# A change to a kernel

A Trainium2 kernel in raw Bass. Each change is traced through the code before it is run; then its result is given, and at the end why.

## The inputs

From the reference program:

~~~python
D_MODEL = 1024
BATCH = 1
SEQ = 512
DEPTH = 2
GRID_W = 64
CTX_LEN = 256
HA = 4
DA = 64
HB = 8
NOPE_B = 64
ROPE_B = 32
V_B = 64
Q_RANK = 256
KV_RANK = 128
HC = 8
KVC = 2
G_C = HC // KVC
DC = 64
WINDOW = 128
BRANCH_W = 512
N_BRANCH = 3
Q_BLOCK = 128
D_FF = 2816
CONV_W = 3
ROPE_BASE = 10000.0
EPS = 1e-6
NEG_INF = -1e30
N_MOD = 6
MLA_SCALE = (NOPE_B + ROPE_B) ** -0.5
IN_WIDTHS = (HA * 2 * DA, HA * 2 * DA, HA * 2 * DA, Q_RANK, KV_RANK, ROPE_B, HC * DC, KVC * DC, KVC * DC)
IN_SPLITS = tuple(int(v) for v in np.cumsum(IN_WIDTHS)[:-1])
N_IN = int(sum(IN_WIDTHS))
MIX_WIDTH = D_MODEL
SSD_HEADS = 8
SSD_HEAD_DIM = 64
SSD_INNER = SSD_HEADS * SSD_HEAD_DIM
SSD_GROUPS = 2
SSD_STATE = 128
SSD_CONV = 4
SSD_CHUNK = 256
SSD_XBC = SSD_INNER + 2 * SSD_GROUPS * SSD_STATE
SC_HEADS = 4
SC_HEAD_DIM = 64
SC_WIDTH = SC_HEADS * SC_HEAD_DIM
SC_CONV = 3
NSA_HEADS = 4
NSA_HEAD_DIM = 64
NSA_WIDTH = NSA_HEADS * NSA_HEAD_DIM
NSA_KV = NSA_HEAD_DIM
CMP_BLOCK = 32
NEG = -1e30
def setup_inputs(seed=0):
    out = dict(first_inputs(seed))
    for name, value in second_inputs(seed + 1).items():
        if name != "x":
            out[name + "_2"] = value
    return out
def setup_inputs(seed=0):
    import zlib
    import numpy as np
    out = dict(_drawn_inputs(seed))
    spreads = {}
    factors = {'g_norm1': 8.0,
     'lam': 5.02,
     'g_diff': 8.0,
     'g_cq': 8.0,
     'g_ckv': 8.0,
     'sink': 8.0,
     'b_gate': 8.0,
     'g_norm2': 3.742,
     'conv_b': 3.916,
     'ssd_d_2': 5.028,
     'ssd_norm_w_2': 3.178,
     'cmp_k_pos_2': 64.0,
     'cmp_v_pos_2': 29.553,
     'ffn_norm_w_2': 3.112,
     'ffn_conv_b_2': 3.179,
     'final_norm_w_2': 8.738,
     'cmp_k_w1_2': 3.162,
     'cmp_k_w2_2': 3.18}
    for name, (base, spread) in spreads.items():
        noise = np.random.default_rng([zlib.crc32(name.encode()), seed]).standard_normal(out[name].shape)
        drawn = base * np.exp(spread * noise) if base else spread * noise
        out[name] = jnp.asarray(drawn.astype(out[name].dtype))
    for name, factor in factors.items():
        out[name] = (out[name] * factor).astype(out[name].dtype)
    return out
~~~

## The kernel

This version passes the check below. Parts that the changes do not touch are left out, as marked.

~~~python
from contextlib import ExitStack, nullcontext
import numpy as np
import concourse.bass as bass
from concourse import mybir
F32 = mybir.dt.float32
F32R = mybir.dt.float32r
ALU = mybir.AluOpType
ACT = mybir.ActivationFunctionType
AX = mybir.AxisListType
P = 128
D = 1024
KT = D // P
LAT, CTX = 512, 256
T = CTX + LAT
LATC, CTXC = (CTX, T), (0, CTX)
DEPTH = 2
EPS = 1e-6
NEG = -1e30
FF_TILES = 22
SLOT = 12 * P
SPLIT_SLOT = 11 * P
RING = 2
# ... lines 23 to 27 left out
        self.sem, self.base = sem, 0
# ... lines 29 to 38 left out
ADA_FIRST = 16
# ... lines 40 to 42 left out
class Scope:
# ... lines 44 to 46 left out
    def sbuf(self, name, *shape, dtype=F32):
        return self.ctx.enter_context(self.k.nc.sbuf_tensor(f"{name}_{self.number}", list(shape), dtype))
# ... lines 49 to 51 left out
        self.sources, self.small_at, self.tables_at = sources, small_at, tables_at
# ... lines 53 to 56 left out
        self.ring = with_ctx.sbuf("weight_ring", P, RING, SLOT)
        self.probs = with_ctx.sbuf("probs", P, 4, T)
# ... lines 59 to 67 left out
        self.psum = ctx.enter_context(nc.psum_tensor("banks", [P, 8, BANK], F32))
# ... lines 69 to 76 left out
        self.product_ready = signal("product_ready")
# ... lines 78 to 101 left out
        self.gates_ready = signal("gates_ready")
        self.gate_product = signal("gate_product")
# ... lines 104 to 111 left out
        self.high_ready = signal("high_ready")
        self.low_ready = signal("low_ready")
        self.gains_ready = signal("gains_ready")
        self.normed_ready = signal("normed_ready")
# ... lines 116 to 122 left out
        self.rounded_ready = signal("rounded_ready")
# ... lines 124 to 131 left out
        self.panel_landed = [ctx.enter_context(nc.semaphore(f"panel_landed_{s}")) for s in range(RING)]
# ... lines 133 to 135 left out
        at, width = self.tables_at[name]
        return self.tables[:, at:at + width]
    def vec(self, name):
        at, width = self.small_at[name]
        return self.small[:, at:at + width]
# ... lines 141 to 144 left out
    def load_panel(self, sp, n):
        if n < len(self.sources):
            array, index = self.sources[n]
            sp.dma_start(self.ring[:, n % RING, 0:array.shape[2]], array[index]).then_inc(
                self.panel_landed[n % RING], 16)
    def take_panels(self, count):
        n = self.next_panel
        self.next_panel += count
        return n
    def ends(self, **raised):
        for name, n in raised.items():
            self.signals[name].stage_ends(n)
# ... lines 157 to 161 left out
        def _(sp):
            for target, name in ((k.small[:, :], "small"), (k.cond, "cond"), (lams, "lam"),
                                 (k.basics[:, :, :], "basics")):
                sp.dma_start(target, k.inp[name]).then_inc(k.prep_loaded.sem, 16)
            sp.wait_ge(*k.prep_loaded(4 * 16))
            sp.dma_start(k.stream[:, :, :], k.inp["tokens"]).then_inc(k.tokens_loaded.sem, 16)
        @block.gpsimd
        def _(pool):
            for n in range(ADA_RING):
                pool.dma_start(k.ada_ring[:, n, :], k.ada_sources[n]).then_inc(k.ada_landed[n], 16)
# ... lines 172 to 200 left out
        def _(act):
            act.wait_ge(*k.prep_loaded(4 * 16))
            act.activation(k.cond, k.cond, ACT.Silu)
            act.wait_ge(*k.prep_vector(5))
            act.activation(k.scalars[:, 4:8], k.scalars[:, 0:4], ACT.Exp).then_inc(k.prep_scalar.sem, 1)
    k.ends(prep_loaded=64, prep_vector=12, prep_scalar=1, taps_added=16, hidden_ready=16,
           product_stored=16, gate_product=16)
# ... lines 208 to 213 left out
        at = D * (done % slots)
# ... lines 215 to 221 left out
    bias = k.vec(f"b_ada{l}")[:, a:b].unsqueeze(2).to_broadcast([P, b - a, streams])
# ... lines 223 to 225 left out
def load_modulations(k, pool, first, count, loaded=0):
    done = 0
    for n in range(first + loaded, first + count):
        at = n
# ... lines 230 to 234 left out
    at = 8 + 24 * which
# ... lines 236 to 238 left out
def norm(k, groups, dim, ranges, split=None, modulation=None, summed=False, ahead=0, block=None):
# ... lines 240 to 243 left out
    before = [sum(len(ranges_of[h]) for h in range(g)) for g in range(len(groups) + 1)]
# ... lines 245 to 253 left out
        def _(pool):
            subtract_ahead(k, pool, ahead)
# ... lines 256 to 291 left out
        def _(pe):
            n = 0
            for g, group in enumerate(() if summed else groups):
                if g >= 2:
                    pe.wait_ge(*k.deviation_ready(before[g - 1]))
                for i in range(len(group)):
                    pe.wait_ge(*k.squares_ready(n + 1))
                    for s, (a, b, _) in enumerate(ranges_of[g]):
                        last = pe.matmul(k.psum[:, sums(g, s), 0:b - a], k.table("ones"),
                                         k.probs[:, n % 2, a:b], start=(i == 0), stop=(i == len(group) - 1))
                    last.then_inc(k.squares_summed.sem, 1)
                    n += 1
# ... lines 304 to 330 left out
    k.ends(squares_ready=squares, squares_summed=squares, deviation_ready=before[-1],
           inverse_ready=before[-1], scaled_ready=tiles_before[-1],
           high_ready=len(flat) if split else 0, low_ready=len(flat) if split and not going_on else 0,
           normed_ready=len(flat) if going_on else 0,
           gains_ready=1 if modulation else 0)
def stream_norm(k, l, which, target, ranges, split=None, columns=(0, T), summed=False, ahead=0, block=None):
# ... lines 337 to 341 left out
def triple(stationary, moving):
    return [(stationary[0], moving[0]), (stationary[0], moving[1]), (stationary[1], moving[0])]
def split_tiles(k, block, sources, highs, lows):
    @block.scalar
    def _(act):
        split_ahead(k, act, 1)
        for source, high in zip(sources, highs):
            act.activation(high, source, ACT.Copy).then_inc(k.high_ready.sem, 1)
    @block.gpsimd
    def _(pool):
        subtract_ahead(k, pool, 1)
    @block.vector
    def _(dve):
        for n, (source, high, low) in enumerate(zip(sources, highs, lows)):
            dve.wait_ge(*k.high_ready(n + 2))
            dve.tensor_tensor(low, source, high.bitcast(F32), ALU.subtract).then_inc(k.normed_ready.sem, 1)
    k.ends(high_ready=len(sources), normed_ready=len(sources))
def split_high(k, act, n0, panel, width, busy):
    act.wait_ge(*k.landed(n0 + panel))
    if busy is not None:
        act.wait_ge(*busy)
    act.activation(k.splits[0][:, (n0 + panel) % RING, 0:width], k.slot(n0 + panel)[:, 0:width],
                   ACT.Copy).then_inc(k.high_ready.sem, 1)
def split_low(k, dve, n0, r, width, ready):
    s = (n0 + r) % RING
    dve.wait_ge(*ready)
    dve.tensor_tensor(k.splits[1][:, s, 0:width], k.ring[:, s, 0:width],
                      k.splits[0][:, s, 0:width].bitcast(F32), ALU.subtract).then_inc(k.low_ready.sem, 1)
# ... lines 370 to 379 left out
def split_parts(k, n0, r, at, width=P):
    s = (n0 + r) % RING
    return k.splits[0][:, s, at:at + width], k.splits[1][:, s, at:at + width]
# ... lines 383 to 385 left out
def project_inputs(k, l, context, mixed, highs, lows, keys, values, latents, window_keys, window_values):
    nc, ada = k.nc, ADA_FIRST if l == 0 else 0
    n0 = k.take_panels(VALUE_PANELS + TILE_JOBS)
# ... lines 389 to 406 left out
    with nc.Block() as block:
        @block.sync
        def _(sp):
            if ada:
                last = ada - 1
                sp.wait_ge(k.ada_landed[last % ADA_RING], 16 * (last // ADA_RING + 1))
                for n in range(RING):
                    k.load_panel(sp, n)
            for panel in range(VALUE_PANELS + TILE_JOBS):
                sp.wait_ge(*k.low_ready(panel + 1))
                k.load_panel(sp, n0 + panel + RING)
                if panel == VALUE_PANELS:
                    sp.dma_start(k.tables[:, :], k.inp["tables"]).then_inc(k.constants_loaded.sem, 16)
# ... lines 420 to 484 left out
        def _(pool):
            if ada:
                load_modulations(k, pool, 0, ada, ADA_RING)
            for q in ROTATED:
                i = q - ROPE_KEY
                pool.wait_ge(*stored(q))
                if i == 0:
                    pool.wait_ge(*k.constants_loaded(16))
                else:
                    pool.wait_ge(*k.roped(i))
                pool.tensor_tensor(k.probs[:, 0, 0:LAT], targets[q][:, CTX:T], k.table(f"cos_{table(q)}"),
                                   ALU.mult).then_inc(k.cosine_part.sem, 1)
        @block.scalar
        def _(act):
# ... lines 499 to 532 left out
            for c in range(KT):
                for s, (a, b) in enumerate(columns):
                    act.wait_ge(*k.scaled_ready(2 * c + s + 1))
                    act.activation(highs[:, c, a:b], scaled(c)[:, a:b], ACT.Identity,
                                   bias=k.mods[:, l, c, s:s + 1]).then_inc(k.rounded_ready.sem, 1)
# ... lines 538 to 646 left out
    k.ends(constants_loaded=16, squares_ready=KT + 3, squares_summed=KT + 2, deviation_ready=2 + latent_sums,
           inverse_ready=2 + latent_sums, scaled_ready=2 * KT + 2 * len(queried) + 2, rounded_ready=2 * KT,
           normed_ready=2 * KT, gains_ready=1, high_ready=jobs, low_ready=jobs, product_ready=jobs,
# ... lines 650 to 652 left out
        k.ends(modulated=k.rows_done, tokens_loaded=16)
def project_latents(k, l, context, mixed, keys, values, latents, rope_queries, squares):
    nc = k.nc
    n0 = k.take_panels(2)
# ... lines 657 to 671 left out
        def _(sp):
            sp.wait_ge(*k.product_ready(6))
            k.load_panel(sp, n0 + RING)
            sp.wait_ge(*k.cosine_part(2))
            sp.wait_ge(*k.sine_part(2))
            sp.dma_start(k.tables[:, 0:5 * P], k.inp["near"]).then_inc(k.constants_loaded.sem, 16)
            sp.wait_ge(*k.product_ready(TILES + TOKENS))
            k.load_panel(sp, n0 + 1 + RING)
            sp.wait_ge(*k.constants_loaded(16))
# ... lines 681 to 733 left out
        def _(pool):
            for m in range(2):
                pool.wait_ge(*k.product_stored(m + 1))
                pool.tensor_tensor(scratch[:, 2 * m, 0:LAT], rope_queries[:, m, CTX:T], k.table("cos_32"),
                                   ALU.mult).then_inc(k.cosine_part.sem, 1)
        @block.scalar
        def _(act):
            act.activation(inverse[:, :], squares[:, :], ACT.Sqrt, bias=k.scalars[:, 12:13],
                           scale=1.0 / P).then_inc(k.deviation_ready.sem, 1)
            for q, (_, _, job_columns, target) in enumerate(jobs):
                act.wait_ge(*k.product_ready(q + 1))
                for s, (a, b) in enumerate(job_columns):
                    last = act.activation(target[:, a:b], bank(q, s), ACT.Copy, scale=96 ** -0.5 if q < 6 else 1.0)
                last.then_inc(k.product_stored.sem, 1)
            for t in range(TOKENS):
                q = TILES + t
                act.wait_ge(*k.product_ready(q + 1))
                act.activation(values[:, t, :], k.psum[:, 2 * (q % 2), :], ACT.Copy).then_inc(k.product_stored.sem, 1)
# ... lines 752 to 782 left out
    k.ends(deviation_ready=1, inverse_ready=1, product_ready=TILES + TOKENS, product_stored=TILES + TOKENS,
           diagonal_ready=4, head_turned=4, head_stored=4 * len(queried), rope_swapped=2, cosine_part=2, sine_part=2,
           constants_loaded=16)
def attention(k, steps, turned, spare, scratch=None):
# ... lines 787 to 806 left out
    with nc.Block() as block:
        @block.tensor
        def _(pe):
            def score(t):
# ... lines 811 to 814 left out
                for i in range(parts):
                    for j in range(2):
                        a, b, stationary, moving, begins, ends = steps[t]["maps"][j][i]
# ... lines 818 to 853 left out
        def _(dve):
# ... lines 855 to 860 left out
            def maximum(t, j):
                m, step = 2 * t + j, steps[t]
                bias, sink = one(biases, m), step["sink"]
# ... lines 864 to 866 left out
                dve.tensor_tensor_reduce(probs(m), scores(m, step["keys"]), step["mask"], -1.0,
                                         3e38 if sink is None else sink[j][1], ALU.add, ALU.min,
                                         accum_out=bias).then_inc(k.max_ready.sem, 1)
            def normalise(t, j):
# ... lines 871 to 882 left out
                    link(dve.scalar_tensor_tensor(inverse, inverse, one(sums, m - 1), step["subtract"], ALU.mult,
                                                  ALU.mult))
# ... lines 885 to 889 left out
                elif step["gate"] is not None:
                    dve.tensor_scalar(p, p, inverse, step["gate"][j], ALU.mult, ALU.mult).then_inc(
# ... lines 892 to 913 left out
        def _(act):
            def exponential(t, j):
                m, step = 2 * t + j, steps[t]
                p, bias = probs(m), one(biases, m)
# ... lines 918 to 920 left out
                act.activation(p, p, ACT.Exp, bias=bias, scale=-1.0, accum_out=one(sums, m)).then_inc(
                    k.exp_ready.sem, 1)
            def copy(t, j):
                n, rows, width = per * t + j, min(P, steps[t]["keys"]), len(chunks(steps[t])) * P
# ... lines 925 to 927 left out
                act.activation(turned[n % slots][0:rows, 0:width], turning()[0:rows, 0:width],
                               ACT.Copy).then_inc(k.turned_copied.sem, 1)
# ... lines 930 to 947 left out
    k.ends(scores_ready=2 * U, max_ready=2 * U, exp_ready=2 * U, probs_ready=per * U, probs_turned=per * U,
           turned_copied=per * U, output_ready=U, output_stored=sum(step["last"] for step in steps),
           vector_link=k.linked, squares_ready=0 if scratch is None else U)
def merge(k, block, l, mixed, highs, lows, merged, context, ada):
    nc, count = k.nc, 24
    @block.scalar
    def _(act):
        if ada:
            act.wait_ge(*k.prep_loaded(16))
            act.activation(k.cond, k.cond, ACT.Silu).then_inc(k.prep_scalar.sem, 1)
        split_ahead(k, act, 1)
    @block.gpsimd
    def _(pool):
        subtract_ahead(k, pool, 1)
        if ada:
            load_modulations(k, pool, ADA_FIRST, ada)
    n0 = k.take_panels(count)
    assert take_ahead(k) == 1
    array = k.sources[n0][0]
    R = 2 if context else 1
    width, gate_width = 12 * P, KT * P
    bias = k.vec(f"b_gate{l}")
    regions = [(0, LATC)] + ([(1, CTXC)] if context else [])
    before = (-2, 0, 1, 3, 5, 6)
    def banks(q, region):
        b = 4 * (q % 2)
        if region == 0:
            return k.psum[:, b, 0:LAT], k.psum[:, b + 1, 0:LAT]
        return k.psum[:, b + 2, 0:CTX], k.psum[:, b + 2, CTX:2 * CTX]
    @block.sync
    def _(sp):
        if ada:
            sp.dma_start(k.cond, k.inp["cond"]).then_inc(k.prep_loaded.sem, 16)
        with sp.Fori(0, count // 2 - 1) as i:
            for r in range(2):
                sp.wait_ge(*k.product_ready(i * (2 * R) + (r + 1) * R))
                sp.dma_start(k.ring[:, (n0 + r) % RING, 0:width], array[i * 2 + r + 2]).then_inc(
                    k.panel_landed[(n0 + r) % RING], 16)
        for j in (count - 2, count - 1):
            sp.wait_ge(*k.product_ready(R * (j + 1)))
            k.load_panel(sp, n0 + j + RING)
    @block.tensor
    def _(pe):
        with pe.Fori(0, count // 6) as i:
            for q in range(6):
                branch = q % 3
                pe.wait_ge(*k.low_ready(i * 6 + (q + 1)))
                pe.wait_ge(*k.gate_product(i * (10 * R) + before[q] * R))
                for region, (a, b) in regions:
                    gate, part = banks(q, region)
                    for c in range(KT):
                        for j, (w, x) in enumerate(triple(split_parts(k, n0, q, c * P),
                                                          (highs[:, c, a:b], lows[:, c, a:b]))):
                            pe.matmul(gate, w, x, start=(c + j == 0), stop=(c == KT - 1 and j == 2))
                    for c in range(4):
                        last = pe.matmul(part, k.slot(n0 + q)[:, (KT + c) * P:(KT + c + 1) * P],
                                         mixed[:, 4 * branch + c, a:b], start=(c == 0), stop=(c == 3))
                    last.then_inc(k.product_ready.sem, 1)
    @block.scalar
    def _(act):
        for n in range(count):
            i, q = divmod(n, 6)
            if n + 1 < count:
                split_high(k, act, n0, n + 1, gate_width, k.product_ready(R * n) if n else None)
            for region, (a, b) in regions:
                act.wait_ge(*k.product_ready(n * R + region + 1))
                act.wait_ge(*k.gate_product(i * (10 * R) + before[q] * R))
                act.activation(k.probs[:, q % 2, a:b], banks(q, region)[0], ACT.Sigmoid,
                               bias=bias[:, q % 3 * KT + n // 3:q % 3 * KT + n // 3 + 1]).then_inc(
                                   k.gates_ready.sem, 1)
    @block.vector
    def _(dve):
# ... lines 1020 to 1025 left out
        def body(i, final):
            step = 0
            for q in range(6):
# ... lines 1029 to 1032 left out
                target = merged[:, bass.ds(i * 2 + q // 3, 1), :].rearrange("p a b -> p (a b)")
                for region, (a, b) in regions:
                    dve.wait_ge(*k.gates_ready(i * (6 * R) + (q * R + region + 1)))
                    part = banks(q, region)[1]
                    if q % 3 == 0:
                        dve.tensor_tensor(target[:, a:b], part, k.probs[:, q % 2, a:b],
                                          ALU.mult).then_inc(k.gate_product.sem, 1)
                        step += 1
                        continue
                    dve.wait_ge(*k.gate_product(i * (10 * R) + step))
                    dve.tensor_tensor(k.probs[:, 2, a:b], part, k.probs[:, q % 2, a:b],
                                      ALU.mult).then_inc(k.gate_product.sem, 1)
                    step += 1
                    dve.wait_ge(*k.gate_product(i * (10 * R) + step))
                    dve.tensor_tensor(target[:, a:b], target[:, a:b], k.probs[:, 2, a:b],
                                      ALU.add).then_inc(k.gate_product.sem, 1)
                    step += 1
        dve.wait_ge(*k.low_ready(1))
        if ada:
            dve.wait_ge(*k.prep_scalar(1))
            for i in range(count // 6 - 1):
                body(i, False)
        else:
            with dve.Fori(0, count // 6 - 1) as i:
                body(i, False)
        body(count // 6 - 1, True)
        if ada:
            modulated = add_modulation_bias(k, dve, 0, ADA_FIRST, 48, 2, modulated)
            modulated = add_modulation_bias(k, dve, 1, 0, 16, 2, modulated)
            modulated = add_modulation_bias(k, dve, 1, 16, 48, 1, modulated)
            dve.wait_ge(*k.modulated(modulated))
        k.modulated_count = modulated
# ... lines 1065 to 1070 stand in the diff
    n0 = k.take_panels(count)
    ahead = take_ahead(k)
    array = k.sources[n0][0]
    R = len(regions)
    per, body_tiles = kt // halves, 2
    first, end = regions[0][0]
    n = end - first
    squared_tiles = k.probs
    panels_per_body = body_tiles * halves
    width = per * P
    total = count // RING
    def bank(r, region):
        return k.psum[:, 4 * r + region, 0:regions[region][0][1] - regions[region][0][0]]
    behind_ffn = halves == 2
    @block.sync
    def _(sp):
        with sp.Fori(0, total - 1) as i:
            for r in range(RING):
                sp.wait_ge(*k.low_ready(i * RING + (r + 1)))
                sp.dma_start(k.ring[:, (n0 + r) % RING, 0:width], array[i * RING + (r + RING)]).then_inc(
                    k.panel_landed[(n0 + r) % RING], 16)
        for j in range(count - RING, count):
            sp.wait_ge(*k.low_ready(j + 1))
            k.load_panel(sp, n0 + j + RING)
    @block.tensor
    def _(pe):
        def products(i, t):
            for half in range(halves):
                p = t * halves + half
                pe.wait_ge(*k.low_ready(i * panels_per_body + (p + 1)))
                if behind_ffn and half == 1:
                    pe.wait_ge(*k.roped(0))
                for region, (_, (a, b), _) in enumerate(regions):
                    if half == 0:
                        pe.wait_ge(*k.product_stored(i * (2 * R) + (t - 2) * R + region + 1))
                    for c in range(per):
                        tile = half * per + c
                        if not behind_ffn and t + region == 0:
                            pe.wait_ge(*k.normed_ready(tile + 1 - kt))
# ... lines 1110 to 1113 left out
                last.then_inc(k.product_ready.sem, 1)
# ... lines 1115 to 1128 left out
        def _(pool):
            for m in range(1, tiles - 1):
                pool.wait_ge(*k.squares_ready(m + 1))
                if m >= 2:
                    pool.wait_ge(*k.squares_added(m - 1))
                pool.tensor_tensor(squared_tiles[:, 2, 0:n], squared_tiles[:, 2, 0:n], squared_tiles[:, m % 2, 0:n],
                                   ALU.add).then_inc(k.squares_added.sem, 1)
# ... lines 1136 to 1156 left out
    def _(dve):
        def body(i, final):
            for r in range(body_tiles):
# ... lines 1160 to 1163 left out
                target = k.stream[:, bass.ds(i * 2 + r, 1), :].rearrange("p a b -> p (a b)")
                for region, ((a, b), _, which) in enumerate(regions):
                    dve.wait_ge(*k.product_ready(i * panels_per_body + (r + 1) * halves))
# ... lines 1167 to 1172 left out
        dve.wait_ge(*k.low_ready(1))
# ... lines 1174 to 1176 left out
    k.ends(product_ready=count, product_stored=R * tiles, high_ready=count, low_ready=count,
           squares_ready=tiles if squares else 0, squares_added=tiles - 2 if squares else 0)
def split_unscaled(k, block, gain, highs, lows, inverse):
    first, width = k.next_panel, KT * P
    x = k.stream[:, :, CTX:T]
    @block.scalar
    def _(act):
        split_high(k, act, first, 0, width, None)
        for c in range(KT):
            act.activation(highs[:, c, :], x[:, c, :], ACT.Copy, scale=gain[:, c:c + 1]).then_inc(
                k.rounded_ready.sem, 1)
            if c == 3:
                split_high(k, act, first, 1, width, None)
        act.activation(inverse, k.psum[:, SQUARES_BANK, 0:LAT], ACT.Sqrt, bias=k.scalars[:, 12:13],
                       scale=1.0 / D).then_inc(k.deviation_ready.sem, 1)
    @block.vector
    def _(dve):
        split_low(k, dve, first, 0, width, k.high_ready(1))
        for c in range(KT):
            dve.wait_ge(*k.rounded_ready(c + 1))
            dve.scalar_tensor_tensor(lows[:, c, :], x[:, c, :], gain[:, c:c + 1], highs[:, c, :].bitcast(F32),
                                     ALU.mult, ALU.subtract).then_inc(k.normed_ready.sem, 1)
            if c == 4:
                split_low(k, dve, first, 1, width, k.high_ready(2))
        dve.wait_ge(*k.deviation_ready(1))
        dve.reciprocal(inverse, inverse).then_inc(k.inverse_ready.sem, 1)
        dve.wait_ge(*k.inverse_ready(1))
    k.ahead = 2
    k.ends(rounded_ready=KT, normed_ready=KT, deviation_ready=1, inverse_ready=1)
def ffn_up(k, block, highs, lows, hidden_highs, hidden_lows, n, weights, biases, causal, late=None):
    nc, count = k.nc, 2 * FF_TILES
    n0 = k.take_panels(count)
    assert take_ahead(k) == 2
    array = k.sources[n0][0]
    width = KT * P
# ... lines 1212 to 1220 left out
    def _(sp):
        with sp.Fori(0, count // 2 - 1) as i:
            for r in range(2):
                sp.wait_ge(*k.low_ready(i * 2 + (r + 1)))
                sp.dma_start(k.ring[:, (n0 + r) % RING, 0:width], array[i * 2 + (r + 2)]).then_inc(
                    k.panel_landed[(n0 + r) % RING], 16)
        for j in (count - 2, count - 1):
            sp.wait_ge(*k.low_ready(j + 1))
            k.load_panel(sp, n0 + j + RING)
    @block.tensor
    def _(pe):
        with pe.Fori(0, FF_TILES // 2) as i:
            for r in range(2):
                for half in range(2):
                    pe.wait_ge(*k.low_ready(i * 4 + (2 * r + half + 1)))
# ... lines 1236 to 1241 left out
                    for c in range(KT):
                        if r + half == 0:
                            pe.wait_ge(*k.normed_ready(c + 1 - KT))
# ... lines 1245 to 1248 left out
                    last.then_inc(k.product_ready.sem, 1)
    @block.scalar
    def _(act):
        def high_hidden(f):
            act.wait_ge(*k.hidden_ready(f + 1))
            act.activation(hidden_highs[:, f, :], buffer(f % 2, 0), ACT.Copy).then_inc(k.shifted_ready.sem, 1)
        for f in range(FF_TILES):
            r = f % 2
            for half in range(2):
                act.wait_ge(*k.product_ready(2 * f + half + 1))
# ... lines 1259 to 1275 left out
    def _(dve):
        def low_hidden(f, r):
            dve.wait_ge(*k.shifted_ready(f + 1))
            high = hidden_highs[:, bass.ds(f, 1), :].rearrange("p a b -> p (a b)")
            low = hidden_lows[:, bass.ds(f, 1), :].rearrange("p a b -> p (a b)")
            dve.tensor_tensor(low, buffer(r, 0), high.bitcast(F32), ALU.subtract).then_inc(k.roped.sem, 1)
        def tile(f, r, last):
            if late is not None:
                dve.wait_ge(*k.taps_added(f * 4 - 4))
            for half in range(2):
                if late is not None:
                    dve.wait_ge(*k.product_ready(f * 2 + (half + 1)))
# ... lines 1288 to 1294 left out
            for o, (tap, shift) in enumerate(others):
                if o:
                    dve.wait_ge(*k.taps_added(f * 4 + 2))
                for half in range(2):
                    s = products(r, half)
                    if shift > 0:
                        target, source = buffer(r, half)[:, shift:n], s[:, 0:n - shift]
                    else:
                        target, source = buffer(r, half)[:, 0:n + shift], s[:, -shift:n]
# ... lines 1304 to 1309 left out
        dve.wait_ge(*k.low_ready(2))
# ... lines 1311 to 1319 left out
    k.ends(product_ready=count, high_ready=count, low_ready=count, centre_ready=2 * FF_TILES,
           taps_added=4 * FF_TILES, gated_ready=FF_TILES, hidden_ready=FF_TILES, shifted_ready=FF_TILES,
           roped=FF_TILES, scaled_ready=0 if late is None else 2 * FF_TILES)
def feed_forward(k, columns, stream, normalise, conv, scale, causal, squares, gain=None):
    a, b = columns
    n = b - a
    with ExitStack() as ctx:
        scope = Scope(k, ctx)
        take_split_ring(k, scope)
        highs, lows = (scope.sbuf(f"normed_{part}", P, KT, n, dtype=F32R) for part in ("high", "low"))
        with k.nc.Block() as block:
# ... lines 1331 to 1333 left out
            with ExitStack() as inner:
                target = None if normalise is None else Scope(k, inner).sbuf("normed", P, KT, n)
                if normalise is not None:
                    normalise(target, [highs[:, c, :] for c in range(KT)], [lows[:, c, :] for c in range(KT)], block)
            with ExitStack() as inner:
                scope = Scope(k, inner)
                hidden = [scope.sbuf(f"hidden_{part}", P, FF_TILES, n, dtype=F32R) for part in ("high", "low")]
                ffn_up(k, block, highs, lows, *hidden, n, *conv, causal, late)
                add_product(k, *hidden, FF_TILES, 2, [((a, b), (0, n), stream)], scale, squares, block)
def take_split_ring(k, scope, width=SPLIT_SLOT):
    k.splits = [scope.sbuf(f"split_{part}", P, RING, width, dtype=F32R) for part in ("high", "low")]
def step(maps, keys, values, out, mask=None, keep=None, sink=None, gate=None, subtract=None, first=True,
         last=True, square=None):
    return dict(maps=maps, keys=keys, values=values, out=out, mask=mask, keep=keep, sink=sink, gate=gate,
                subtract=subtract, first=first, last=last, square=square)
def segments(query, keys, a, b, begins=True, ends=True):
    return [(at - a, min(at + BANK, b) - a, query, keys[:, at:min(at + BANK, b)], begins, ends)
            for at in range(a, b, BANK)]
def first_model_layer(k, l):
    context = l < DEPTH - 1
    ada = 2 * 48 - ADA_FIRST if l == 0 else 0
    with ExitStack() as outer:
        scope = Scope(k, outer)
        mixed = scope.sbuf("mixed", P, 12, T)
        highs, lows = (scope.sbuf(f"normed_{part}", P, KT, T, dtype=F32R) for part in ("high", "low"))
        with ExitStack() as inner:
            mix_branches(k, l, Scope(k, inner), mixed, highs, lows, context)
# ... lines 1361 to 1374 stand in the diff
                            k.mods[:, l, 16:24, :], True, block)
    conv = k.vec(f"conv_w{l}").rearrange("p (a b) -> p a b", a=3), k.vec(f"conv_b{l}")
    for stream, columns in enumerate((LATC, CTXC) if context else (LATC,)):
        n = columns[1] - columns[0]
        feed_forward(k, columns, stream,
                     lambda target, highs, lows, block: stream_norm(k, l, 1, target, [(0, n, stream)], (highs, lows), columns,
                                                             summed=stream == 0, ahead=2, block=block),
                     conv, k.mods[:, l, 40:48, :], causal=False, squares=not context)
def mix_branches(k, l, scope, mixed, highs, lows, context):
    window_keys = scope.sbuf("window_keys", P, T)
    window_values = scope.sbuf("window_values", P, 6, P)
    keys = scope.sbuf("keys", P, 4, T)
    values = scope.sbuf("values", P, 6, 512)
    latents = scope.sbuf("latents", P, 4, T)
    k.tables = scope.sbuf("tables", P, k.inp["tables"].shape[1])
# ... lines 1390 to 1395 left out
    with ExitStack() as ctx:
        take_split_ring(k, Scope(k, ctx), KT * P)
# ... lines 1398 to 1404 left out
    for h in range(4):
        for at, end in q_tiles:
            maps = [segments(mixed[rows, h, at:at + P], keys[rows, h, :], 0, end) for rows in halves]
            steps.append(step(maps, end, [[values[:, c, P * h:P * h + P] for c in range(end // P)]],
                              mixed[:, h, at:at + P], mask=k.scalars[:, 14:15].to_broadcast([P, end]),
                              subtract=k.scalars[:, 8 + l:9 + l],
# ... lines 1411 to 1415 left out
        for at, end in q_tiles:
# ... lines 1417 to 1427 left out
    for r in range(4):
        sink = [(k.vec(f"sink{l}")[:, h:h + 1], k.scalars[:, 16 + 8 * l + h:17 + 8 * l + h]) for h in (r, 4 + r)]
        for n in range(4):
            at = CTX + P * n
            tokens = ([1 + n] if n > 0 else []) + [0, 1, 2 + n] + ([3 + n] if n < 3 else [])
            width = P * len(tokens)
# ... lines 1434 to 1458 left out
def second_branches(k, l, tile, highs, lows, normalise):
    nc = k.nc
    mixed = tile[:, 0:8, :]
# ... lines 1462 to 1492 left out
    with nc.Block() as block:
        normalise(block)
        n0, ahead = k.take_panels(LAST_JOB + 1), take_ahead(k)
        assert ahead == 1
        @block.sync
        def _(sp):
            for panel in range(LAST_JOB + 1):
                sp.wait_ge(*k.low_ready(panel + 1))
                k.load_panel(sp, n0 + panel + RING)
                if panel == WITH_HEADS + HEADS:
                    sp.wait_ge(*k.output_ready(4 * HEADS))
                    for part in range(4):
                        sp.dma_start(cmp_weights[:, part, :], k.inp[f"cmp2_{l}"][part]).then_inc(
                            k.blocks_landed.sem, 16)
        @block.tensor
        def _(pe):
            def job(q):
                pe.wait_ge(*k.low_ready(q + 1))
# ... lines 1511 to 1515 left out
                for c in range(KT):
                    if q == 0:
                        pe.wait_ge(*k.normed_ready(c + 1 - KT))
# ... lines 1519 to 1521 left out
                last.then_inc(k.product_ready.sem, 1)
# ... lines 1523 to 1627 left out
        def _(act):
# ... lines 1629 to 1631 left out
            def gate(m):
                act.wait_ge(*k.taps_added(3 * m + 3))
                act.activation(targets[1 + m], targets[1 + m], ACT.Silu).then_inc(k.gated_ready.sem, 1)
            def store(q, function=ACT.Copy, scale=1.0):
                act.wait_ge(*k.product_ready(q + 1))
# ... lines 1637 to 1647 left out
            act.activation(step_rows[0:64, :], bank(0)[0:64, :], ACT.Identity,
                           bias=k.vec(f"dt_bias{l}")[0:64, :]).then_inc(k.product_stored.sem, 1)
# ... lines 1650 to 1734 left out
        def _(dve):
# ... lines 1736 to 1744 left out
            def taps(m):
                target = targets[1 + m]
# ... lines 1747 to 1753 left out
            def finish_pair(m):
# ... lines 1755 to 1758 left out
                dve.tensor_tensor(mixed[:, m, :], mixed[:, m, :], z[:, m, :], ALU.mult).then_inc(
# ... lines 1760 to 1795 left out
            dve.wait_ge(*k.low_ready(1))
# ... lines 1797 to 1868 left out
    k.ends(product_ready=jobs, product_stored=jobs - CONVOLVED, high_ready=jobs, low_ready=jobs,
           centre_ready=CONVOLVED, taps_added=3 * CONVOLVED, gated_ready=CONVOLVED, steps_value=3, steps_argument=3,
           steps_turned=2, steps_stored=2, swapped_ready=4, column_ready=4, matrix_ready=8, turned_copied=8,
           pool_link=8, scores_ready=HEADS, decay_argument=N, decay_ready=N, weights_ready=N, output_ready=N,
           output_stored=8, rope_swapped=5, cosine_part=5, sine_part=5, roped=5, blocks_landed=64, blocks_gathered=5,
           block_product=3, block_gated=2, squares_ready=4, squares_summed=1, deviation_ready=1, inverse_ready=1,
           vector_link=k.linked)
    steps = []
    for pair in range(2):
        halves = [slice(64 * j, 64 * j + 64) for j in range(2)]
        for n in range(4):
# ... lines 1880 to 1882 left out
            gate = [[gates[:, 12 * n + 3 * h + j:12 * n + 3 * h + j + 1] for h in (2 * pair, 2 * pair + 1)]
# ... lines 1884 to 1892 left out
def plain_norm(k, gain, target, split=None, summed=True, ahead=0, block=None):
# ... lines 1894 to 1896 left out
def load_constants(k, target, name):
    with k.nc.Block() as block:
        @block.sync
        def _(sp):
            sp.dma_start(target, k.inp[name]).then_inc(k.constants_loaded.sem, 16)
    k.ends(constants_loaded=16)
def second_model_layer(k, l):
    with ExitStack() as ctx:
        scope = Scope(k, ctx)
        tile = scope.sbuf("branch_tiles", P, 40, LAT)
        take_split_ring(k, scope, KT * P)
        highs, lows = (scope.sbuf(f"normed_{part}", P, KT, LAT, dtype=F32R) for part in ("high", "low"))
# ... lines 1909 to 1918 left out
    feed_forward(k, LATC, 0, None, conv, None, causal=True, squares=True, gain=k.vec(f"ffn_norm{l}"))
# ... lines 1920 to 1922 left out
        def _(sp):
            sp.dma_start(k.out.rearrange("(c p) t -> p c t", p=P), k.stream[:, :, CTX:T]).then_inc(
                k.result_stored.sem, 16)
            sp.wait_ge(*k.result_stored(16))
def build(nc, inp, out, sources, small_at, tables_at, tables_at_2, stop=None):
# ... lines 1928 to 1942 left out
        at, half = f % dim, dim // 2
# ... lines 1944 to 1958 left out
    at, where = 0, {}
# ... lines 1960 to 1966 left out
def near_keys():
    i, j = np.arange(P)[:, None], np.arange(P)[None, :]
    return np.concatenate([np.where(j >= i, 0, NEG), np.zeros((P, 3 * P)), np.where(j <= i, 0, NEG)],
                          axis=1).astype(np.float32)
# ... lines 1971 to 1999 left out
    return np.concatenate([column(t) for t in w], axis=1)
def lay_out(a):
    small, second_weights, arrays, order = [], [], {}, []
    def add(name, array):
        arrays[name] = np.ascontiguousarray(array)
        order.extend((name, i) for i in range(arrays[name].shape[0]))
    for l in range(DEPTH):
        arrays[f"ada_{l}"] = np.ascontiguousarray(a["w_ada"][l].T).reshape(48, P, D)
        for name in ("b_ada", "g_norm1", "g_norm2", "g_cq", "g_ckv", "g_diff", "b_gate", "conv_b"):
            small.append((f"{name}{l}", column(a[name][l])))
        small.append((f"conv_w{l}", taps(a["conv_w"][l])))
        small.append((f"sink{l}", np.broadcast_to(a["sink"][l], (P, 8))))
        w = a["w_in"][l]
        kr = w[:, 1920:1952]
        query = w[:, 1952:2464].reshape(D, 2, 4, 64).transpose(0, 2, 1, 3).reshape(D, 512)
        add(f"values_{l}", w[:, 1024:1536].reshape(4, 2, P, 512).transpose(0, 2, 1, 3).reshape(4, P, D))
        add(f"inputs_{l}", panels(np.concatenate(
            [w[:, 1536:1920], kr, kr, kr, kr, w[:, 512:1024], w[:, 0:512], w[:, 2464:2592], query,
             w[:, 2592:2720]], axis=1), P))
        uq = a["w_uq"][l].reshape(256, 8, 96)
        turned = uq[:, :, 64:].reshape(256, 2, 2, 2, 32).transpose(0, 1, 3, 2, 4)
        add(f"uq_{l}", panels(np.concatenate([uq[:, :, 0:64].reshape(256, 512), turned.reshape(256, 256)], axis=1),
                              768))
        ukv = a["w_ukv"][l].reshape(P, 8, 2, 64).transpose(0, 2, 1, 3).reshape(P, 1024)
        add(f"ukv_{l}", panels(ukv, 1024))
        branch = np.array(a["w_branch"][l])
# ... lines 2026 to 2032 stand in the diff
        if l < DEPTH - 1:
            for name in (f"up_{l}", f"down_{l}"):
                order.extend((name, i) for i in range(arrays[name].shape[0]))
    small.append(("g_final", column(a["g_final"])))
    for l in range(DEPTH):
        b = {name[:-2]: np.asarray(a[name][l]) for name in a if name.endswith("_2") and name != "final_norm_w_2"}
        for name, key in (("attn_norm", "attn_norm_w"), ("ffn_norm", "ffn_norm_w"), ("ssd_conv_b", "ssd_conv_b"),
                          ("ssd_norm", "ssd_norm_w")):
            small.append((f"{name}{l}", column(b[key])))
        small.append((f"ssd_conv_w{l}", taps(b["ssd_conv_w"])))
        small.append((f"sc_conv{l}", taps(b["sc_conv_w"])))
        small.append((f"ssd_d{l}", column(np.repeat(b["ssd_d"], 64))))
        small.append((f"dt_bias{l}", b["ssd_dt_bias"][:, None]))
        small.append((f"a_log{l}", b["ssd_a_log"][:, None]))
        small.append((f"ffn_conv_w{l}", taps(padded_halves(b["ffn_conv_w"]).reshape(3, -1))))
        small.append((f"ffn_conv_b{l}", column(padded_halves(b["ffn_conv_b"]).reshape(-1))))
        small.append((f"cmp_pos{l}", np.concatenate([b["cmp_k_pos"].T, b["cmp_v_pos"].T], axis=0)))
        second_weights.append((f"cmp_w2{l}", np.concatenate([b["cmp_k_w2"], b["cmp_k_w2"], b["cmp_v_w2"]], axis=1)))
# ... lines 2051 to 2080 left out
def kernel(**inputs):
# ... lines 2082 to 2086 left out
    inp = {name: nc.dram_tensor(f"in_{name}", value.shape, F32, kind="ExternalInput").ap()
           for name, value in arrays.items()}
    out = nc.dram_tensor("out_0", (D, LAT), F32, kind="ExternalOutput").ap()
    sources = [(inp[name], i) for name, i in order]
# ... lines 2091 to 2093 left out
~~~

## The check

Each version is built for the chip and then run in the instruction-level simulator with its race detector on. The run must end, and the outputs must be finite and agree with the reference within bounds. A version can fail by a data race, a semaphore race, a deadlock, NaN or inf, wrong values, a read of memory that it has not written, or a refusal by the build. The simulator fills memory that was never written with NaN and refuses most reads of bytes that still belong to an earlier tile. The race detector takes semaphore waits and drains, with what follows from them, as order. Queue order serves between TensorE's matmuls and transposes, except in the row-tile case below; on another engine it does not order a compute instruction's write after an earlier compute instruction's read, whatever the distance. It also counts as data races, when nothing orders them, two engines on one PSUM bank and 32-partition quadrant, reads included; two matmuls from different row tiles of one tiling mode into one bank and quadrant; and two Pool instructions in which different Q7 cores both read or both write the same 16 partitions, the cores being counted from each operand's start partition. A wait on an engine's compute instruction covers its earlier compute instructions. Most reads of SBUF or PSUM bytes last written under another tensor's name are refused, padding included.

## Change 1, to the kernel above

~~~diff
--- before.py
+++ after.py
@@ -1065,6 +1065,90 @@
     k.ends(product_ready=R * count, gates_ready=R * count, gate_product=R * 40, high_ready=count,
            low_ready=count, modulated=k.modulated_count, prep_loaded=16 if ada else 0,
            prep_scalar=1 if ada else 0)
+def merge_in_parts(k, block, l, mixed, part_highs, part_lows, highs, lows, merged):
+    nc, count = k.nc, 24
+    n0 = k.take_panels(count)
+    array = k.sources[n0][0]
+    width = 12 * P
+    bias = k.vec(f"b_gate{l}")
+    a, b = LATC
+    def banks(n):
+        return k.psum[:, 4 * (n % 2), 0:LAT], k.psum[:, 4 * (n % 2) + 1, 0:LAT]
+    @block.sync
+    def _(sp):
+        with sp.Fori(0, count // 2 - 1) as i:
+            for r in range(2):
+                sp.wait_ge(*k.low_ready(i * 2 + (r + 1)))
+                sp.dma_start(k.ring[:, (n0 + r) % RING, 0:width], array[i * 2 + r + 2]).then_inc(
+                    k.panel_landed[(n0 + r) % RING], 16)
+        for j in (count - 2, count - 1):
+            sp.wait_ge(*k.low_ready(j + 1))
+            k.load_panel(sp, n0 + j + RING)
+    @block.gpsimd
+    def _(pool):
+        split_low(k, pool, n0, 0, width, k.high_ready(1))
+    @block.tensor
+    def _(pe):
+        for branch in range(3):
+            with pe.Fori(0, KT // 2) as i:
+                for r in range(2):
+                    n = branch * KT + r
+                    gate, part = banks(r)
+                    pe.wait_ge(*k.low_ready(i * 2 + (n + 1)))
+                    pe.wait_ge(*k.gate_product(i * 4 + 2 * (n - 1)))
+                    for c in range(KT):
+                        for j, (w, x) in enumerate(triple(split_parts(k, n0, r, c * P),
+                                                          (highs[:, c, a:b], lows[:, c, a:b]))):
+                            pe.matmul(gate, w, x, start=(c + j == 0), stop=(c == KT - 1 and j == 2))
+                    for c in range(4):
+                        if r == 0:
+                            pe.wait_ge(*k.normed_ready(4 * branch + c + 1))
+                        for j, (w, x) in enumerate(triple(split_parts(k, n0, r, (KT + c) * P),
+                                                          (part_highs[:, c, :], part_lows[:, c, :]))):
+                            last = pe.matmul(part, w, x, start=(c + j == 0), stop=(c == 3 and j == 2))
+                    last.then_inc(k.product_ready.sem, 1)
+    @block.scalar
+    def _(act):
+        split_high(k, act, n0, 0, width, None)
+        for n in range(count):
+            branch, tile = divmod(n, KT)
+            if tile == 0:
+                if n:
+                    act.wait_ge(*k.product_ready(n))
+                for c in range(4):
+                    act.activation(part_highs[:, c, :], mixed[:, 4 * branch + c, a:b],
+                                   ACT.Copy).then_inc(k.rounded_ready.sem, 1)
+            if n + 1 < count:
+                split_high(k, act, n0, n + 1, width, k.product_ready(n) if n else None)
+            act.wait_ge(*k.product_ready(n + 1))
+            act.wait_ge(*k.gate_product(2 * (n - 1)))
+            act.activation(k.probs[:, n % 2, 0:LAT], banks(n)[0], ACT.Sigmoid,
+                           bias=bias[:, n:n + 1]).then_inc(k.gates_ready.sem, 1)
+    @block.vector
+    def _(dve):
+        for n in range(count):
+            branch, tile = divmod(n, KT)
+            if tile == 0:
+                for c in range(4):
+                    at = 4 * branch + c
+                    dve.wait_ge(*k.rounded_ready(at + 1))
+                    dve.tensor_tensor(part_lows[:, c, :], mixed[:, at, a:b], part_highs[:, c, :].bitcast(F32),
+                                      ALU.subtract).then_inc(k.normed_ready.sem, 1)
+            if n == 0:
+                dve.wait_ge(*k.low_ready(1))
+            if n + 1 < count:
+                split_low(k, dve, n0, n + 1, width, k.high_ready(n + 2))
+            target, part, gate = merged[:, tile, a:b], banks(n)[1], k.probs[:, n % 2, 0:LAT]
+            dve.wait_ge(*k.gates_ready(n + 1))
+            if branch == 0:
+                dve.tensor_tensor(target, part, gate, ALU.mult).then_inc(k.gate_product.sem, 2)
+                continue
+            dve.wait_ge(*k.gate_product(2 * n))
+            dve.tensor_tensor(k.probs[:, 2, 0:LAT], part, gate, ALU.mult).then_inc(k.gate_product.sem, 1)
+            dve.wait_ge(*k.gate_product(2 * n + 1))
+            dve.tensor_tensor(target, target, k.probs[:, 2, 0:LAT], ALU.add).then_inc(k.gate_product.sem, 1)
+    k.ends(product_ready=count, gates_ready=count, gate_product=2 * count, high_ready=count,
+           low_ready=count, rounded_ready=12, normed_ready=12)
 def add_product(k, highs, lows, kt, halves, regions, scale, squares, block):
     nc, tiles = k.nc, KT
     count = tiles * halves
@@ -1361,14 +1445,19 @@
         with ExitStack() as inner:
             scope = Scope(k, inner)
             merged = scope.sbuf("merged", P, KT, T)
-            take_split_ring(k, scope, KT * P)
+            take_split_ring(k, scope, KT * P if context else SLOT)
+            if not context:
+                part_highs, part_lows = (scope.sbuf(f"part_{part}", P, 4, LAT, dtype=F32R) for part in ("high", "low"))
             if ada:
                 k.ada_ring = scope.sbuf("modulation_ring", P, ADA_RING, D)
                 k.cond = scope.sbuf("condition", P, 2, D)[:, :, :]
                 k.scratch = scope.sbuf("modulation_scratch", P, D)[:, :]
             a, b = (0, T) if context else LATC
             with k.nc.Block() as block:
-                merge(k, block, l, mixed, highs, lows, merged, context, ada)
+                if context:
+                    merge(k, block, l, mixed, highs, lows, merged, context, ada)
+                else:
+                    merge_in_parts(k, block, l, mixed, part_highs, part_lows, highs, lows, merged)
             with k.nc.Block() as block:
                 split_tiles(k, block, *([t[:, c, a:b] for c in range(KT)] for t in (merged, highs, lows)))
                 add_product(k, highs, lows, KT, 1, [(LATC, LATC, 0)] + ([(CTXC, CTXC, 1)] if context else []),
@@ -2026,7 +2115,10 @@
         branch[2] = branch[2].reshape(2, 4, 64, D).transpose(1, 0, 2, 3).reshape(512, D)
         gate = a["w_gate"][l].reshape(KT, P, 3, KT, P).transpose(3, 2, 1, 0, 4).reshape(24, P, KT * P)
         part = branch.reshape(3, 4, P, KT, P).transpose(3, 0, 2, 1, 4).reshape(24, P, 4 * P)
-        add(f"merge_{l}", np.concatenate([gate, part], axis=2))
+        merging = np.concatenate([gate, part], axis=2)
+        if l == DEPTH - 1:
+            merging = merging.reshape(KT, 3, P, -1).swapaxes(0, 1).reshape(24, P, -1)
+        add(f"merge_{l}", merging)
         add(f"out_{l}", panels(a["w_o"][l], P))
         add(f"up_{l}", up_panels(a["w_up"][l]))
         add(f"down_{l}", down_panels(a["w_down"][l]))
~~~

### Trace

1. The diff, in order.
 - It adds `merge_in_parts`: weight ring, both split slots of width 1536, PSUM banks 0, 1, 4, 5, `k.probs` rows 0 to 2, new `part_highs`/`part_lows`, and the signals `low_ready`, `high_ready`, `product_ready`, `gate_product`, `gates_ready`, `rounded_ready`, `normed_ready`.
 - In the layer without context it widens the split ring to SLOT and adds two [128, 4, 512] F32R tensors.
 - It selects the new function when `context` is false.
 - It permutes the last layer's `merge_` array.

2. Panel order. The old index is tile*3 + branch, from `transpose(3, 2, 1, 0, 4)` for the gate and `transpose(3, 0, 2, 1, 4)` for the part. `reshape(KT, 3, P, -1).swapaxes(0, 1)` makes it branch*8 + tile. The new code uses `divmod(n, KT)`: n=0 is branch 0 tile 0, n=9 is branch 1 tile 1, n=23 is branch 2 tile 7. The old bias column was branch*8 + tile, which is now n. `l == DEPTH - 1` is exactly the layer where `context = l < DEPTH - 1` is false. Layout and user agree, and the shape stays [24, 128, 1536].

3. Can the ring be overwritten early? The DMA at i, r brings panel 2i+r+2 after `low_ready(2i + r + 1)`. At i=0, r=0 panel 2 waits for low of panel 0. At i=10, r=1 panel 23 waits for `low_ready(22)`. The tail loads the next stage's two panels after 23 and 24. Raw panels are now read only by `split_high` and `split_low`, since both matmul groups use `split_parts`. The low waits for the high, so `low_ready` covers both readers. The weaker wait than in `merge` is sufficient, because `k.slot` is gone from the matmuls.

4. Split slots. `split_high(... n + 1 ...)` waits `product_ready(n)`, meaning products 0 to n-1 are complete. The slot's last reader is product n-1. At n=0 there is no wait: panel 1 enters slot 1 of a fresh ring. `split_low` of n+1 waits `high_ready(n + 2)`, and ACT raises that after the same product wait. Highs count 1 + 23 = 24. PE takes `split_parts(k, n0, r, ...)`; branch*8 + 2i is even, so the slot parity is right on all trips. Width 1536 equals SLOT.

5. Two engines raise `low_ready`: Pool for panel 0, DVE for panels 1 to 23. Could a DVE increment meet `low_ready(1)`? DVE waits `low_ready(1)` at n=0 before its first `split_low`, so Pool's increment always comes first. Pool's operands are SBUF, its data is ordered by `high_ready(1)` behind ACT's landed wait, and it runs no second instruction here. The semaphore question closes on that wait. Total 24.

6. Part tensors. ACT writes `part_highs` at n=0, 8, 16; for n=8 it first waits `product_ready(8)`. Product 7 is the last reader of branch 0's parts. DVE's old reads of `part_highs` came before `normed_ready(4)`, which PE awaited before those products, so they are ordered too. DVE rewrites `part_lows` behind `rounded_ready(9)` onward, hence behind product 7. PE at r=0 waits `normed_ready(4*branch + c + 1)`: 1 to 4, 5 to 8, 9 to 12. The r=1 tile follows on the same queue after those waits. Both signals end at 12, as declared.

7. `gate_product`. Branch 0 raises it by 2 per tile; later tiles raise 1 and 1, so after tile m it is 2m+2. PE waits `i * 4 + 2 * (n - 1)`: for true n=2 that is 2, for n=11 (branch 1, i=1, r=1) 4+16=20, for n=23 12+32=44. Each is the value after tile n-2, the last user of the same banks. ACT waits the same before `k.probs[:, n % 2]`. At n=0 the target is base-2; layer 0 has already advanced the base by 80 (R=2), so it is met. The end is 48 = 2*count.

8. Is `then_inc(k.gate_product.sem, 2)` legal on DVE? The Trainium skill's overview states that compute semaphores increment by 1 and DMA semaphores by 16. Every other printed compute increment is 1. No printed check refuses 2, and the numbering is consistent if the update is applied as written. This remains a build risk that no printed line settles.

9. DVE's own hazards. At n=8, `gate_product(16)` covers branch 0's write of `merged` tile 0. The write of `k.probs[:, 2]` at n=9 waits 18, covering the add that read it at n=8. The add waits 2n+1 for the product. For n=23 the waits are 46 and 47. In branch 0 every target is fresh and reads `probs` behind `gates_ready(n + 1)`. Every merged latent column is thus written before `split_tiles` reads it.

10. PSUM. ACT reads bank 0 or 4 and DVE bank 1 or 5, both behind `product_ready(n + 1)`, DVE through `gates_ready`. PE meanwhile writes the other parity, and returns only after tile n-2 is finished. Each output is 512 fp32, one bank. Each group starts at c+j=0 in its own bank and ends at c=7, j=2 or c=3, j=2. The [128,128] by [128,512] F32R pairs match the gate products' form.

11. Deadlock at a branch change. Before n=8, ACT split panel 8 at n=7 and DVE made its low, so PE runs gate matmuls and then waits for `normed_ready(5)`. ACT needs only product 7 complete to start. Panel 9's DMA needs `low_ready(8)`, made at DVE n=6. DVE then gets `rounded_ready(5)`. No cycle forms. At the start, panel 1's low needs only `high_ready(2)`, issued before ACT's first product wait.

12. Space, per partition: ring 12288, probs 12288, stream 24576, mixed 36864, highs and lows 49152, merged 24576, splits 24576, parts 16384; sum 200704 of about 212992, leaving 12288 for small tensors. The unchanged input projection holds ring, probs, stream 49152, mixed 36864, highs and lows 49152, windows 6144, keys, values and latents 36864, splits 16384: 194560 plus `tables`. Cosine and sine tables of 512 columns for two widths would add 8192, giving 202752, above the new total. The table width line is left out, so this is strong but not certain. Small tensors estimated from `lay_out` are near 4.5 KB, plus `basics` and modulations.

13. Following state. `merge` called `take_ahead`; the new function splits panel 0 itself and leaves no ahead panel, so the count begins at zero for `split_tiles`, whose `split_ahead(k, act, 1)` addresses the next panel. The bodies of these helpers are left out. `modulated` and the prep signals get no increment and no end, which agrees.

14. Weighing: no data or semaphore race, and the values follow the old formula with the part product in split precision. The residual risks are the increment of 2 and the space margin, both build matters. The riskiest new access is ACT's overwrite of `part_highs` at n=8 and 16, closed by `act.wait_ge(*k.product_ready(n))`. The forecast is a pass.

Verdict before the run: it passes the check (chance of passing: 80 in 100).

### Result

The version passed the check. It also gave the right result on a Trainium2 chip.

## Why change 1 passed

A near version failed with a semaphore race:

~~~text
SemaphoreRace: SP (I-25182) waits for semaphore $140 low_ready >= 197, which can be met by Pool (I-14590) (incremented it to 197) and also by DVE (I-15059) (incremented it to 198): on hardware the wait may pass after either.
~~~

From that version to this one:

~~~diff
--- before.py
+++ after.py
@@ -1135,4 +1135,6 @@
                     dve.tensor_tensor(part_lows[:, c, :], mixed[:, at, a:b], part_highs[:, c, :].bitcast(F32),
                                       ALU.subtract).then_inc(k.normed_ready.sem, 1)
+            if n == 0:
+                dve.wait_ge(*k.low_ready(1))
             if n + 1 < count:
                 split_low(k, dve, n0, n + 1, width, k.high_ready(n + 2))
~~~

The weak point is `low_ready`, raised here by two engines. Pool runs `split_low(k, pool, n0, 0, width, k.high_ready(1))` for panel 0; DVE runs `split_low` for panels 1 to 23.

DVE's first `split_low` waits only for `high_ready(2)`, which ACT raises and which says nothing about Pool. The added `if n == 0: dve.wait_ge(*k.low_ready(1))` puts Pool's increment before DVE's first.

In the near version that wait is absent. The message has SP waiting for `low_ready >= 197`, with Pool's increment to 197 and DVE's to 198 both able to meet it. This fits SP's first wait, `low_ready(1)`, on a base of 196. If DVE came first, SP could reload panel 0's slot of the ring while Pool still read it. PE's first wait is the same `low_ready(1)` and could let it read panel 0's low split unfinished; the message does not name PE. With the wait, 197 can come only from Pool.

The deciding rule is the message's: a wait must not be one that different, unordered increments can meet.

The other risks also close. ACT rewrites `part_highs` behind `product_ready(n)`, PE reuses banks behind `gate_product`, and the host permutation matches `divmod(n, KT)`.

The trace in hindsight. The forecast was right. Step 5 decided it: it asked whether a DVE increment could meet `low_ready(1)` and closed that on the very line the near version lacks. The final step named the `part_highs` overwrite as the riskiest access instead, a lesser hazard that is properly closed. Step 6 has a false number: DVE's first rewrite of `part_lows`, at n=8, waits for `rounded_ready(5)`, not `rounded_ready(9)`, which belongs to n=16 and follows product 15. Its conclusion holds, because ACT raises counts 5 to 8 only after `product_ready(8)`. Step 11's statement that panel 1's low needs only `high_ready(2)` leaves out the `low_ready(1)` wait of step 5; Pool meets that wait from `high_ready(1)` alone, so still no cycle forms. Step 8's doubt is settled: the increment of 2 was accepted by build and simulator, and the chip run gave the right result, although the skill's overview says compute semaphores increment by 1. Step 12's total of 200704 bytes recounts correctly; its tables size and small-tensor estimate were guesses, and the build shows that the space sufficed. Step 13 rested on the left-out bodies of `take_ahead` and `split_ahead`.

To carry over. When the first step of a series moves to a second engine that raises the same semaphore, check that the engine raising the later counts makes its own increments after the first one, or after the waits that the first one is to meet, since a wait on data readiness from a third engine that says nothing about the first one does not order the two.
